# A change to a kernel

A Trainium2 kernel in raw Bass. Each change is traced through the code before it is run; then its result is given, and at the end why.

## The inputs

From the reference program:

~~~python
D_MODEL = 1024
BATCH = 1
SEQ = 256
DEPTH = 1
DEC_BATCH = 8
DEC_SEQ = 1
PAST_LEN = 1024
PAGE_SIZE = 128
HEAD_DIM = 64
D_ATTN = D_MODEL // 2
N_HEADS = D_ATTN // HEAD_DIM
N_KV_HEADS = N_HEADS // 4
GROUP = N_HEADS // N_KV_HEADS
WINDOW = 128
ATTN_BLOCK = 128
ROT_DIM = HEAD_DIM // 4
ROPE_THETA = 500000.0
D_RNN = D_MODEL - D_ATTN
N_RNN_BLOCKS = 8
RNN_BLOCK_W = D_RNN // N_RNN_BLOCKS
CONV_WIDTH = 4
LRU_C = 8.0
D_MIX = D_ATTN + D_RNN
KV_W = N_KV_HEADS * HEAD_DIM
D_IN = D_ATTN + 2 * KV_W + 2 * D_RNN
N_EXPERTS = 32
TOP_K = 4
D_FF_EXPERT = D_MODEL
SWIGLU_LIMIT = 7.0
SWIGLU_ALPHA = 1.702
MOE_BLOCK = 128
EPS = 1e-6
kernel_name = "hymba_swa_sink_rglru_moe_step"
~~~

The reference program's inputs, by name, type and shape:

~~~text
x_prompt: float32 [1, 256, 1024]
x_sample: float32 [8, 1, 1024]
cache_k: float32 [1, 8, 128, 2, 64]
cache_v: float32 [1, 8, 128, 2, 64]
state_conv: float32 [1, 8, 3, 512]
state_h: float32 [1, 8, 512]
g_mix_norm: float32 [1, 1024]
w_in: float32 [1, 1024, 1792]
g_q_norm: float32 [1, 64]
g_k_norm: float32 [1, 64]
attn_sinks: float32 [1, 8]
conv_w: float32 [1, 4, 512]
conv_b: float32 [1, 512]
w_lru_a: float32 [1, 8, 64, 64]
b_lru_a: float32 [1, 8, 64]
w_lru_x: float32 [1, 8, 64, 64]
b_lru_x: float32 [1, 8, 64]
lru_lambda: float32 [1, 512]
g_attn_out: float32 [1, 512]
g_rnn_out: float32 [1, 512]
w_out: float32 [1, 1024, 1024]
g_ffn_norm: float32 [1, 1024]
w_router: float32 [1, 1024, 32]
b_router: float32 [1, 32]
w_gate_up: float32 [1, 32, 1024, 2048]
b_gate_up: float32 [1, 32, 2048]
w_down: float32 [1, 32, 1024, 1024]
b_down: float32 [1, 32, 1024]
~~~

## The kernel

This version passes the check below. Parts that the changes do not touch are left out, as marked.

~~~python
from contextlib import ExitStack
import concourse.bass as bass
from concourse import mybir
F32 = mybir.dt.float32
I32 = mybir.dt.int32
U32 = mybir.dt.uint32
ALU = mybir.AluOpType
ACT = mybir.ActivationFunctionType
AX = mybir.AxisListType.X
P = 128
D = 1024
KT = D // P
# ... lines 13 to 15 left out
NT = 3
# ... lines 17 to 19 left out
HD = 64
NC = 4
DG = 512
E = 32
# ... lines 24 to 26 left out
CAP = 64
N_OVER = 16
ITEMS = E + N_OVER
PIECES = 6
GU = 4
SLOTS = 10
PIECE = 4 * FF
POS0 = 4096
EPS = 1e-6
SCALE = HD ** -0.5
LRU_C = 8.0
LIMIT = 7.0
ALPHA = 1.702
PAIRS = E // 2
ADDS = 8
EARLY = 1
BIAS = 12
ROUND = 5
PLACE = ((6, 7), (4, 5))
# ... lines 46 to 52 stand in the diff
R_CONV, R_H0, R_CW, R_CB, R_BA, R_BX, R_LAM, R_GR, R_GA, N_VROWS = 0, 24, 32, 36, 37, 38, 39, 40, 41, 42
def hybrid_layer(nc, a, o):
    ctx = ExitStack()
    with ctx:
        def sb(name, shape, dt=F32):
            return ctx.enter_context(nc.sbuf_tensor(name, shape, dt))
        def sem(name):
            return ctx.enter_context(nc.semaphore(name))
        EXTRA = 12222
        mem = sb("mem", [P, SLOTS * PIECE + EXTRA])
        ovi = sb("ovi", [1, 1 + N_OVER], I32)
        slot = [mem[:, PIECE * s:PIECE * s + PIECE] for s in range(SLOTS)]
        def beyond(n0, n):
            return mem[:, SLOTS * PIECE + n0:SLOTS * PIECE + n0 + n]
        small = beyond(64, 64)
        smx = beyond(128, 64).rearrange("p (a b) -> p a b", a=4)
        sink_p = beyond(202, 8)
        sink_s = beyond(210, 1)[0:64, :]
        gm = beyond(212, KT)
        gateT = beyond(0, T)[0:E, :]
        x_row = beyond(264, NT * D).rearrange("p (i n) -> p i n", i=NT)
        xg = x_row[:, 2, :]
        xq = beyond(3336, D // 4)
# ... lines 76 to 81 left out
        def cc(name, p0=0, p1=P):
            return beyond(*coff[name])[p0:p1, :]
        ident = cc("ident")
# ... lines 85 to 88 left out
        yT = beyond(3948, NC * T).rearrange("p (c t) -> p c t", c=NC)
        qk = beyond(5004, 5 * T).rearrange("p (c t) -> p c t", c=5)
        xc = beyond(6324, NC * T).rearrange("p (c t) -> p c t", c=NC)
        yg = xc
        xe = beyond(7380, NC * (3 + NP_)).rearrange("p (c t) -> p c t", c=NC)
        bd = beyond(8928, 8 * P).rearrange("p (a c n) -> p a c n", a=2, c=NC)
        kv_new = beyond(10916, 3 * P).rearrange("p (b n) -> p b n", b=3)
        vT = beyond(11300, T)
        wr = beyond(11564, KT * E).rearrange("p (k e) -> p k e", k=KT)
        brt = beyond(11820, E)
        qbd = beyond(11852, NS * 8).rearrange("p (b h) -> p b h", b=NS)
        vecg = beyond(11948, NC * N_VROWS + 10)
        vec = vecg[:, 0:NC * N_VROWS].rearrange("p (c r) -> p c r", c=NC)
        vg = vecg[:, NC * N_VROWS:]
        xs, ctmp, osum = (beyond(12126 + 32 * j, 32).rearrange("p (c b) -> p c b", c=NC) for j in range(3))
        ps = ctx.enter_context(nc.psum_tensor("ps", [P, 8, 512], F32))
# ... lines 105 to 115 left out
        xn_row = beyond(3948, 2 * WIDE).rearrange("p (i n) -> p i n", i=2)
        xnq = beyond(3948 + 2 * WIDE, D // 4 + 3)
        idxg = beyond(6264, 3)
        gft = beyond(6268, KT)
        g_sb = beyond(6324, DG)
        up_sb = beyond(6836, DG)
        act_sb = up_sb
        gated = beyond(7348, T)
        place_cols = beyond(7612, NT * ITEMS).rearrange("p (i m) -> p i m", i=NT)
        gate_cols = beyond(7756, NT * ITEMS).rearrange("p (i m) -> p i m", i=NT)
        chosen = beyond(7612, 2 * NT * ITEMS)
        xT_t = beyond(7900, KT * P)
        xT = xT_t.rearrange("p (k t) -> p k t", k=KT)
        bdf = beyond(8928, 8 * P)
        oh = bdf[:, 0:384]
        oht = bdf[:, 384:768]
        rt = bdf[:, 768:1024]
# ... lines 133 to 139 stand in the diff
        actT = g_sb.rearrange("p (j t) -> p j t", j=4)
        actT_first = xg[:, DG:D].rearrange("p (j t) -> p j t", j=4)
        LAST_PAIR = [(odd, j) for odd in range(2) for j in range(GU)] + [(odd, GU + h) for odd in range(2) for h in range(2)]
        w_out = [slot[3 - half].rearrange("p (c n) -> p c n", c=NC) for half in range(2)]
        scr = mem[:, 4 * PIECE:6 * PIECE]
        diag_x = [scr[:, P * i:P * i + P] for i in range(NT)]
        v0 = scr[0:KT, 384:512]
        ones_t = scr[:, 2200:2328]
        rb = scr[:, 2400:2400 + T]
        st10 = scr[0:10, 1400:1400 + T]
        v1 = scr[0:N_VROWS, 4096:4608]
        v2 = scr[0:10, 4608:4736]
        sqq = scr[:, 0:5 * T].rearrange("p (c t) -> p c t", c=5)
        p1_sb = scr[:, 0:2048].rearrange("p (h k) -> p h k", h=8)
        p0_sb = scr[:, 2048:3072].rearrange("p (h k) -> p h k", h=8)
        sq_a = scr[:, 0:NC * T].rearrange("p (c t) -> p c t", c=NC)
        sq_as = scr[:, 1100:1100 + P]
        pT = scr[:, 3072:6144].rearrange("p (g n) -> p g n", g=6)
        kc = scr[:, 6144:7168].rearrange("p (b n) -> p b n", b=NS)
        vc = scr[:, 7168:8192].rearrange("p (b n) -> p b n", b=NS)
        kcT = kc
        s_sb = scr[0:64, 6144:6273]
        s_nT = scr[:, 6280:6344]
        s_pT = scr[:, 6344:6408]
        s_dT = scr[0:NS, 6408:6472]
        s_dg = scr[0:64, 6472:6480]
        st0 = scr[0:3, 6480:6992]
        st1 = x_row[0:NS, 2, 0:512]
        st2 = x_row[0:9, 2, 512:1024]
        rs_a, rs_r = smx[:, 0, 0:NT], smx[:, 1, 0:NT]
        s_id = sem("ident_and_gmix_landed")
        s_con, s_vrow, s_kc, s_vc, s_bd, s_misc, s_wout, s_gf = map(
            sem, ("const_landed", "vrows_landed", "kcache_landed", "vcache_landed",
                  "gatew_landed", "misc_landed", "wout_landed", "gffn_landed"))
# ... lines 174 to 180 stand in the diff
        names = ("ss_x", "ms_x", "rstd_x", "diag", "rb_mm", "rb_cp", "sum_o", "ht_tr", "ht_cp", "proj", "proj_cp", "y_cp", "gelu", "kc_tr", "kc_cp", "v_ev", "v_tr", "v_cp", "sqqk", "msqk", "ivqk", "rsqk", "qn", "rotd", "sin",
                 "bcd", "roped", "conv", "lam_in", "lamexp", "sp", "gate", "gate_s", "av", "u2", "us", "rnn", "mixed",
                 "sq_o", "ms_o", "iv_o", "rs_o",
                 "scores", "masked", "neg_m", "exps", "pn", "p_tr", "p_cp", "p_cp2", "pv", "o_cp", "qbd_r",
                 "sc_t", "sc_cp", "sc_tr", "s_rd", "s_neg", "s_exp", "s_pn", "s_ptr", "s_pcp", "s_pv",
                 "kr_tr", "krow_cp", "st_tr", "st_cp", "out_a", "xmid_a", "out_r", "xq_in", "xq", "xq_tr",
                 "xq_cp", "xmid", "wr_g", "xn1", "ss_f", "ms_f", "rstd_f",
                 "xnt_tr", "xnt_cp", "xnt_cp2", "logit", "topd", "tope", "mask", "posd", "ovd", "gt_tr", "gt_cp")
        S = {n: sem(n) for n in names}
        s_kout, s_tok, s_bdn, s_hout, s_cout, s_wout_r = map(sem, ("kv_stored", "tokens_landed", "down_bias_landed", "h_stored",
                                                             "conv_stored", "wout_rnn_landed"))
# ... lines 192 to 197 stand in the diff
                  "results_placed", "results_added", "up_done", "outputs_stored"))
# ... lines 199 to 205 stand in the diff
        XBANK = (4, 6)
        block = ctx.enter_context(nc.Block())
        def counter():
            n = {}
            def up(s, k=1):
                n[s.name] = n.get(s.name, 0) + k
                return n[s.name]
            return up
        @block.sync
        def _(sp):
            xp = a["x_prompt"].rearrange("b t d -> (b t) d")
            xsm = a["x_sample"].rearrange("b t d -> (b t) d")
            for i in range(2):
                sp.dma_start(x_row[:, i, :], xp[P * i:P * i + P, :]).then_inc(s_x[i], 16)
            sp.dma_start(x_row[0:NS, 2, :], xsm).then_inc(s_x[2], 16)
            sp.dma_start(ident, a["const"][:, 0:P]).then_inc(s_id, 16)
            sp.dma_start(v0, a["g_mix_norm"].rearrange("l (k p) -> (l k) p", p=P)).then_inc(s_id, 16)
# ... lines 223 to 240 left out
            for j in range(1, len(CONST_GROUPS)):
                n0 = sum(GROUP_WIDTH[:j])
                sp.dma_start(beyond(con_at[j], GROUP_WIDTH[j]), a["const"][:, n0:n0 + GROUP_WIDTH[j]]).then_inc(s_con, 16)
            def load_piece(s, e, j):
                if j < GU:
                    src = w_gu[bass.ds(e * D + j * 2 * P, 2 * P), :].rearrange("(p t) n -> p t n", t=2)
                    sp.dma_start(slot[s].rearrange("p (t n) -> p t n", t=2), src).then_inc(s_slot[s], 16)
                else:
                    src = w_dn[bass.ds(e * FF + (j - GU) * 4 * P, 4 * P), :].rearrange("(p t) n -> p t n", t=4)
                    sp.dma_start(slot[s].rearrange("p (t n) -> p t n", t=4), src).then_inc(s_slot[s], 16)
# ... lines 251 to 253 left out
                sp.dma_start(w_out[0][64 * g:64 * g + 64, :, :],
                             a["w_out"][0, 256 * g:256 * g + 256, :].rearrange("(c d) n -> d c n", d=HD)
                             ).then_inc(s_wout, 16)
            sp.dma_start(w_out[1], a["w_out"][0, DG:D, :].rearrange("(c p) n -> p c n", p=P)).then_inc(s_wout_r, 16)
            for i in range(2):
                load_first(i)
            sp.wait_ge(S["proj"], 14)
            load_first(6)
            load_first(7)
            sp.wait_ge(S["pv"], 2)
            sp.wait_ge(S["ms_o"], 1)
            load_first(4)
            sp.wait_ge(S["s_pv"], 1)
            sp.wait_ge(s_cout, 32)
            load_first(5)
            sp.wait_ge(S["out_a"], 5)
            load_first(3)
# ... lines 271 to 279 stand in the diff
            sp.wait_ge(S["out_r"], 5)
            load_first(2)
            sp.wait_ge(S["logit"], NT)
            load_first(9)
            turn = ROUND * 2 * PIECES
            with sp.Fori(0, 2) as u:
                for n in range(turn):
                    x, j = divmod(SLOTS + n, PIECES)
                    sp.wait_ge(m_used, u * turn + (n + 1))
                    load_piece(n % SLOTS, u * (2 * ROUND) + x, j)
            sp.wait_ge(S["ovd"], 1)
            sp.dma_start(bias_dn, a["b_down"][0]).then_inc(s_bdn, 16)
            for i in range(2 * turn + SLOTS, (E - 2) * PIECES):
                sp.wait_ge(m_used, i - SLOTS + 1)
                load_piece(i % SLOTS, i // PIECES, i % PIECES)
            for i, (odd, j) in enumerate(LAST_PAIR, (E - 2) * PIECES):
                sp.wait_ge(m_used, i - SLOTS + 1)
                if i < E * PIECES - 1:
                    load_piece(i % SLOTS, E - 2 + odd, j)
                else:
                    src = w_dn[E * FF - 4 * P:E * FF, :].rearrange("(p t) n -> p t n", t=4)
                    dst = slot[i % SLOTS].rearrange("p (t n) -> p t n", t=4)
                    sp.dma_start(dst[:, 0:2, :], src[:, 0:2, :]).then_inc(s_slot[i % SLOTS], 16)
                    sp.dma_start(dst[:, 2:4, :], src[:, 2:4, :]).then_inc(s_last, 16)
            n_over = sp.value_load(ovi[0:1, 0:1], min_val=0, max_val=N_OVER // 2)
            with sp.If(n_over > 0):
                with sp.Fori(0, n_over) as m:
                    sp.wait_ge(m_used, m * (2 * PIECES) + E * PIECES)
                    for odd in range(2):
                        e = sp.value_load(ovi[0:1, bass.ds(m * 2 + 1 + odd, 1)], min_val=0, max_val=E - 1)
                        for j in range(PIECES):
                            again, s = divmod(PIECES * odd + j, SLOTS)
# ... lines 312 to 315 left out
            done = (PAIRS - 1) * ADDS
# ... lines 317 to 332 left out
        def _(pool):
# ... lines 334 to 351 left out
            pool.dma_start(brt[:, :], a["b_router"].to_broadcast([P, E])).then_inc(s_misc, 16)
            pool.dma_start(sink_p[:, :], a["attn_sinks"].to_broadcast([P, 8])).then_inc(s_misc, 16)
# ... lines 354 to 374 left out
            def per_channel(r):
                return vec[:, :, r:r + 1].to_broadcast([P, NC, NS])
            pool.wait_ge(s_misc, 16 * 11)
            pool.wait_ge(S["ht_cp"], 9)
            then(pool.tensor_tensor(wr[:, :, :], wr[:, :, :], vg[:, 2:2 + KT, None].to_broadcast([P, KT, E]), ALU.mult),
# ... lines 380 to 400 left out
            def sum_squares(n, sq, sqs):
# ... lines 402 to 404 left out
                then(pool.tensor_copy(sqs.rearrange("p (j s) -> p j s", s=NS),
                                      sq[:, 0, None, NP_:T].to_broadcast([P, P // NS, NS])), "sum_o")
# ... lines 407 to 414 left out
        def _(act):
# ... lines 416 to 434 left out
            for k in range(NT):
# ... lines 436 to 574 left out
            exp_top(0)
            exp_top(1)
            exp_top(2)
            def copy_rows(g, half):
                act.wait_ge(m_xg, 2 * g + (half + 1))
                act.activation(xg[:, 512 * half:512 * half + 512].rearrange("p (b n) -> p b n", b=2), ps[:, 4 + 2 * half:6 + 2 * half, 0:256],
                               ACT.Copy).then_inc(m_xr, 1)
            def copy_x(g, half):
                act.wait_ge(m_xtr, 2 * g + (half + 1))
                for j in range(4):
                    kt = 4 * half + j
                    act.activation(xT[:, kt, :], ps[:, XBANK[half], P * j:P * j + P], ACT.Copy,
                                   scale=gft[:, kt:kt + 1]).then_inc(m_xT, 1)
            def sigmoid(q, odd):
                act.wait_ge(m_g, q + 1)
                act.activation(sig_sb[odd], g_sb, ACT.Sigmoid, scale=ALPHA).then_inc(m_sig, 1)
            def copy_act(q, dst=actT):
# ... lines 592 to 608 stand in the diff
                copy_act(p * 2 + 1)
                if ahead:
                    copy_x(p + 1, 0)
                    copy_x(p + 1, 1)
            act.wait_ge(s_hout, 32)
            act.wait_ge(s_cout, 32)
            copy_rows(0, 0)
            copy_rows(0, 1)
            act.wait_ge(s_gf, 16)
            copy_x(0, 0)
            copy_x(0, 1)
# ... lines 620 to 626 stand in the diff
            copy_act(E - 2, actT_first)
            sigmoid(E - 1, 1)
            copy_act(E - 1)
            act.wait_ge(m_used, PIECES * E)
# ... lines 631 to 644 stand in the diff
            def then(ins, name=None):
                s = S[name] if name else s_dve
                n = up(s)
                ins.then_inc(s, 1)
                dve.wait_ge(s, n)
            def inv(dst, src, scale):
                then(dve.tensor_scalar(dst, src, scale, EPS, ALU.mult, ALU.add))
            def mean_x(k):
                i = SEQ[k]
                dve.wait_ge(S["ss_x"], k + 1)
                r = slice(0, ROWS[i])
                inv(small[r, 4 + i:5 + i], small[r, i:i + 1], 1.0 / D)
                then(dve.reciprocal(small[r, 4 + i:5 + i], small[r, 4 + i:5 + i]), "ms_x")
            def diag(k):
                i = SEQ[k]
                dve.wait_ge(S["rstd_x"], k + 1)
                r = slice(0, ROWS[i])
                then(dve.tensor_scalar(diag_x[i][r, 0:ROWS[i]], ident[r, 0:ROWS[i]], small[r, 8 + i:9 + i], None,
# ... lines 663 to 694 left out
            cosb = cc("cos")[:, None, :].to_broadcast([P, 5, T])
            sinb = cc("sin")[:, None, :].to_broadcast([P, 5, T])
# ... lines 697 to 709 left out
            maskb = cc("mask")[:, None, :].to_broadcast([P, 8, 256])
# ... lines 711 to 726 left out
            def over_sums(n, pt, w_):
# ... lines 728 to 731 left out
                then(dve.tensor_tensor(pt[:, :, :], pt[:, :, :], sums[:, :, None].to_broadcast([P, 8, w_]), ALU.mult),
# ... lines 733 to 748 left out
            then(dve.tensor_scalar(small[:, 28:32], acc, -LRU_C / 2, None, ALU.mult), "sp")
            dve.wait_ge(S["sc_tr"], 1)
            then(dve.tensor_tensor(s_dg[:, :], ps[0:64, 6, 64:72], cc("diag", 0, 64), ALU.mult))
# ... lines 752 to 766 left out
            then(dve.tensor_scalar(s_dg[:, :], cc("diag", 0, 64), s_sb[:, 128:129], None, ALU.mult), "s_pn")
# ... lines 768 to 772 left out
            def attn_gain(n):
                return vec[:, :, R_GA:R_GA + 1].to_broadcast([P, NC, n])
# ... lines 775 to 823 left out
            inverse(rs_a, ps[:, 1, 0:NT], "iv_o")
# ... lines 825 to 831 left out
            inverse(rs_r, ps[:, 1, 8:8 + NT], "iv_o")
# ... lines 833 to 856 left out
            lg = rt[:, 64:160].rearrange("p (i e) -> p i e", i=NT)
            mx8 = rt[:, 0:24].rearrange("p (i k) -> p i k", i=NT)
            ix8 = rt[:, 24:48].bitcast(U32).rearrange("p (i k) -> p i k", i=NT)
            ex = rt[:, 48:60].rearrange("p (i k) -> p i k", i=NT)
            ixf, gt = (rt[:, 160 + 12 * j:172 + 12 * j].rearrange("p (i k) -> p i k", i=NT) for j in range(2))
            sm = rt[:, 220:223]
            msk = oht[:, 0:96].rearrange("p (i e) -> p i e", i=NT)
            ohv = oh.rearrange("p (i k e) -> p i k e", i=NT, k=TK)
            def top4(k):
# ... lines 866 to 871 left out
                then(dve.tensor_tensor(ex[:, i, :], mx8[:, i, 0:4], mx8[:, i, 0:1].to_broadcast([P, TK]),
# ... lines 873 to 875 left out
                then(dve.tensor_tensor(ohv[:, i], cc("iota")[:, None, :].to_broadcast([P, TK, E]),
                                       ixf[:, i, :, None].to_broadcast([P, TK, E]), ALU.is_equal))
                if i == 2:
                    then(dve.tensor_scalar(ohv[:, i], ohv[:, i], cc("valid"), None, ALU.mult))
                then(dve.tensor_reduce(msk[:, i, :], ohv[:, i].rearrange("p k e -> p e k"), AX, ALU.add), "mask")
            def gates(k):
# ... lines 882 to 886 left out
                then(dve.tensor_tensor(ohv[:, i], ohv[:, i], gt[:, i, :, None].to_broadcast([P, TK, E]), ALU.mult))
                then(dve.tensor_reduce(gate_cols[:, i, 0:E], ohv[:, i].rearrange("p k e -> p e k"), AX, ALU.add))
            def places(k):
# ... lines 890 to 894 left out
                dve.tensor_tensor(oneh[:, i, :].rearrange("p (a s) -> p a s", a=2),
                                  cc("slot")[:, None, :].to_broadcast([P, 2, CAP]),
                                  place_cols[:, i, 0:2, None].to_broadcast([P, 2, CAP]),
# ... lines 898 to 903 left out
            add_r(1, 0, 3)
            copy_f(0)
            mean_f(0)
            add_r(1, 1, 4)
            dve.wait_ge(S["out_r"], 5)
            add_quarters(4, rs_r, "xq")
            mean_f(1)
            top4(0)
            copy_q()
            top4(1)
            mean_f(2)
            places(0)
            places(1)
            top4(2)
            places(2)
            for k in range(NT):
                gates(k)
# ... lines 921 to 926 stand in the diff
                                  place_cols[:, :, bass.ds(g * 2, 2)][:, :, :, None].to_broadcast([P, NT, 2, CAP]),
                                  ALU.is_equal).then_inc(m_oh, 1)
                put_gates(bass.ds(g * 2, 2))
            cnt, ext, incl, excl = rt[:, 64:96], rt[:, 96:128], rt[:, 128:160], oh[:, 0:E]
            dve.wait_ge(S["posd"], NT + 1)
            then(dve.tensor_copy(cnt, ps[:, 3, 0:E]))
            exps, nth = rt[:, 160:160 + N_OVER], rt[:, 176:176 + N_OVER]
            m8 = oh[:, 128:128 + 8 * E].rearrange("p (m e) -> p m e", e=E)
            sel8 = oht[:, 0:8 * E].rearrange("p (m e) -> p m e", e=E)
            def over_e(row):
                return row[:, None, :].to_broadcast([P, 8, E])
            def over_counts():
                then(dve.tensor_scalar(ext, cnt, float(CAP), None, ALU.is_gt))
                for j in range(2, -(-T // CAP)):
                    then(dve.scalar_tensor_tensor(out=ext, in0=cnt, scalar=float(CAP * j), in1=ext,
                                                  op0=ALU.is_gt, op1=ALU.add))
                then(dve.tensor_tensor_scan(incl, ext, ext, 0.0, ALU.add, ALU.bypass))
                then(dve.tensor_tensor(excl, incl, ext, ALU.subtract))
            def over_half(h):
                r8 = slice(8 * h, 8 * h + 8)
                m_b = cc("iota")[:, r8, None].to_broadcast([P, 8, E])
                then(dve.tensor_tensor(m8, over_e(incl), m_b, ALU.is_le))
                then(dve.tensor_reduce(exps[:, r8], m8, AX, ALU.add))
                then(dve.tensor_tensor(sel8, over_e(cc("iota")), exps[:, r8, None].to_broadcast([P, 8, E]),
                                       ALU.is_equal))
                then(dve.tensor_tensor(m8, sel8, over_e(excl), ALU.mult))
                then(dve.tensor_reduce(nth[:, r8], m8, AX, ALU.add))
                then(dve.tensor_tensor(nth[:, r8], nth[:, r8], cc("iota")[:, r8], ALU.subtract))
                then(dve.tensor_scalar(nth[:, r8], nth[:, r8], float(CAP), -float(CAP), ALU.mult, ALU.add))
                for i in range(NT):
                    for t in (place_cols, gate_cols):
                        then(dve.tensor_tensor(m8, sel8, over_e(t[:, i, 0:E]), ALU.mult))
                        then(dve.tensor_reduce(t[:, i, E + 8 * h:E + 8 * h + 8], m8, AX, ALU.add))
                    then(dve.tensor_tensor(place_cols[:, i, E + 8 * h:E + 8 * h + 8], place_cols[:, i, E + 8 * h:E + 8 * h + 8],
                                           nth[:, r8], ALU.add))
            def over_list():
                ov = rt[0:1, 192:193 + N_OVER]
                twice = rt[0:1, 210:210 + N_OVER // 2]
                then(dve.tensor_scalar(twice, cc("iota", 0, 1)[:, 0:N_OVER // 2], 2.0, None, ALU.mult))
                then(dve.tensor_scalar(twice, twice, incl[0:1, E - 1:E], None, ALU.is_lt))
# ... lines 967 to 972 stand in the diff
            def place_gates(p):
                dve.wait_ge(m_idx, p + 1)
                for a_ in range(2):
                    r = slice(64 * a_, 64 * a_ + 64)
                    dve.tensor_scalar(gated[r, :], tokens[r, :], idxg[r, 0:1], idxg[r, 1 + a_:2 + a_], ALU.is_equal,
                                      ALU.mult).then_inc(m_gated, 1)
            def add(n):
                dve.wait_ge(m_pl, 3 * n + 1)
                for j in range(4):
                    r = slice(32 * j, 32 * j + NS)
                    dve.tensor_tensor(xq[r, :], xq[r, :], ps[r, 0, 0:256], ALU.add).then_inc(m_add, 1)
                for i in range(2):
                    dve.wait_ge(m_pl, 3 * n + (i + 2))
                    for h in range(2):
                        half = x_row[:, i, 512 * h:512 * h + 512]
                        dve.tensor_tensor(half, half, ps[:, PLACE[i][h], :], ALU.add).then_inc(m_add, 1)
            def activate(q, odd):
# ... lines 990 to 998 left out
                dve.wait_ge(m_sig, q + 1)
                dve.tensor_tensor(act_sb, up_sb, sig_sb[odd], ALU.mult).then_inc(m_act, 1)
            def copy_y(q, odd):
                dve.wait_ge(m_used, PIECES * q + PIECES)
                for n in range(2):
                    dve.tensor_copy(y_sb[n][64 * odd:64 * odd + 64, :], ps[64 * n:64 * n + 64, 0, :]).then_inc(m_ysb, 1)
            def pair(p, ahead, between=(), first=False):
                if ahead:
                    choose(p + 1)
                activate(p * 2, 0)
                if not first:
                    dve.wait_ge(m_add, ADDS * p - ADDS)
                    add(p - 1)
                copy_y(p * 2, 0)
                place_gates(p)
                for part in between:
# ... lines 1015 to 1020 stand in the diff
                if not first:
                    dve.wait_ge(m_add, ADDS * p)
            dve.wait_ge(S["gt_tr"], 1)
            dve.tensor_copy(idxg, ps[:, 7, 256:259]).then_inc(m_idx, 1)
            dve.wait_ge(s_tok, 16)
            pair(0, True, (over_counts, lambda: over_half(0)), first=True)
            pair(1, True, (lambda: over_half(1), over_list))
            with dve.Fori(2, PAIRS - 1) as p:
                pair(p, True)
            activate(E - 2, 0)
            dve.wait_ge(m_add, ADDS * (PAIRS - 2))
            add(PAIRS - 2)
            place_gates(PAIRS - 1)
            activate(E - 1, 1)
            dve.wait_ge(m_used, PIECES * E - 2)
            for n in range(2):
                dve.tensor_copy(y_sb[n][0:64, :], ps[64 * n:64 * n + 64, 0, :]).then_inc(m_ysb, 1)
            dve.wait_ge(m_used, PIECES * E)
            dve.tensor_copy(y_sb[0][64:128, :], ps[0:64, 3, :]).then_inc(m_ysb, 1)
            dve.wait_ge(m_add, ADDS * (PAIRS - 1))
# ... lines 1041 to 1046 stand in the diff
            dve.wait_ge(m_add, ADDS * n_over + ADDS * (PAIRS - 1))
            add(n_over + PAIRS - 1)
        @block.tensor
        def _(pe):
            def transpose(out, in_, k):
                return pe.transpose(out, in_, ident[0:k, 0:k])
            pe.wait_ge(s_id, 32)
            transpose(ps[:, 6, 0:KT], v0, KT)
            def h_block(n, kt):
                for i in range(NT):
                    r = slice(0, ROWS[i])
                    pe.wait_ge(s_x[i], 16)
                    mm = transpose(ps[:, n % 2, P * i:P * i + ROWS[i]], x_row[r, i, P * kt:P * kt + P], ROWS[i])
                mm.then_inc(S["ht_tr"], 1)
            def vectors(n):
                pe.wait_ge(s_vrow, 16 * 15)
                for c in range(NC):
# ... lines 1064 to 1077 left out
            pe.wait_ge(S["diag"], NT)
            for i in range(NT):
# ... lines 1080 to 1103 left out
            for c in range(5):
                pe.wait_ge(S["sqqk"], c + 1)
                mm = pe.matmul(ps[0:10, 0, 0:T], cc("ind10")[:, 10 * c:10 * c + 10], sqq[:, c, :],
                               start=(c == 0), stop=(c == 4))
            mm.then_inc(S["msqk"], 1)
            for c in range(5):
                pe.wait_ge(S["qn"], c + 1)
                mm = pe.matmul(ps[:, 2 + c, 0:T], cc("rot"), qk[:, c, :], start=True, stop=True)
# ... lines 1112 to 1119 left out
            for c in range(5):
                for g in range(2):
                    pick = ident[0:10, 2 * c + g:2 * c + g + 1].to_broadcast([10, HD])
                    mm = pe.matmul(ps[64 * g:64 * g + 64, 2 + c, 0:T], pick, st10, start=True, stop=True)
# ... lines 1124 to 1235 left out
            def mean_squares(sq, sqs, col, name):
                for i in range(NT):
                    lhs = sqs if i == 2 else sq[:, 0, P * i:P * i + P]
                    mm = pe.matmul(ps[:, 1, col + i:col + i + 1], lhs, cc("mean"), start=True, stop=True)
# ... lines 1240 to 1300 left out
            pe.matmul(ps[:, 3, 16:17], cc("same"), small[:, 38:39], start=True, stop=True).then_inc(S["xq_tr"], 1)
            logits_sample()
            msk = oht[:, 0:96].rearrange("p (i e) -> p i e", i=NT)
            def count_before(i):
                for j in range(i + 1):
                    if i != j:
                        lhs = cc("ones", 0, ROWS[j])
                    else:
                        lhs = cc("trq" if i == 2 else "tri", 0, ROWS[j])
# ... lines 1310 to 1343 left out
            for j in range(NT):
                mm = pe.matmul(ps[:, 3, 0:E], cc("ones", 0, ROWS[j]), msk[0:ROWS[j], j, :],
                               start=(j == 0), stop=(j == NT - 1))
# ... lines 1347 to 1353 left out
                    mm = gather_tile(j, 1, True)
                    if j % 2:
                        mm.then_inc(m_xg, 1)
            def x_transposes(g, half):
                pe.wait_ge(m_xr, 2 * g + (half + 1))
                pe.sem_inc(m_passed, 1)
                for j in range(4):
                    c = 512 * half + 2 * P * (j // 2) + j % 2
                    mm = transpose(ps[:, XBANK[half], P * j:P * j + P], xg[:, c:c + 2 * P - 1:2], P)
                mm.then_inc(m_xtr, 1)
            def slot_sums():
                for i in range(NT):
                    r = slice(0, ROWS[i])
                    pe.matmul(ps[:, 7, 256:259], oneh[r, i, :], (xnq[r, D // 4:] if i == 2 else xn_row[r, i, D:WIDE]), start=(i == 0), stop=(i == NT - 1))
            def first_gates():
                pe.wait_ge(m_oh, NT + 2)
                slot_sums()
# ... lines 1371 to 1377 stand in the diff
                    total = -(-(E * PIECES - s) // SLOTS)
                    pe.wait_ge(s_slot[s], r * (32 if s < 2 * PIECES - SLOTS else 16) + 16 * (total + again + 1))
                else:
                    pe.wait_ge(s_slot[s], r * (16 * ROUND * 2 * PIECES // SLOTS) + 16 * (again + 1))
                return slot[s]
            def piece_last(odd, j):
                return (E - 2) * PIECES + LAST_PAIR.index((odd, j))
            def gate_up(p, r, odd, pieces, over=False, first=False):
                for kt in range(KT):
                    if first:
                        pe.wait_ge(m_xT, kt + 1)
                    if first and kt == 4:
                        first_gates()
                    if kt % 2 == 0:
                        w = landed(r, pieces + kt // 2, over)
                    for n in range(2):
                        for h in range(2):
                            c = 2048 * (kt % 2) + 1024 * h + 512 * n
                            mm = pe.matmul(ps[64 * h:64 * h + 64, 1 + n, :], xT[:, kt, 64 * odd:64 * odd + 64],
# ... lines 1397 to 1409 stand in the diff
                for j in range(4):
                    mm = transpose(ps[:, 3, P * j:P * j + P], act_sb[:, j:j + 4 * P - 3:4], P)
                mm.then_inc(m_atr, 1)
            def down(p, r, odd, pieces, over, ahead=False):
                pe.wait_ge(m_aT, p * 2 + (odd + 1))
                for h in range(2):
                    w = landed(r, pieces + GU + h, over)
                    for j in range(4):
                        for n in range(2):
                            mm = pe.matmul(ps[64 * n:64 * n + 64, 0, :], actT[:, j, 64 * h:64 * h + 64],
                                           w[:, 1024 * j + 512 * n:1024 * j + 512 * n + 512],
                                           start=(h == 0 and j == 0), stop=(h == 1 and j == 3))
                    mm.then_inc(m_used, 1)
                    if ahead and h == 0:
                        x_transposes(p + 1, 1)
            down_biases = [bias_dn[:, 512 * n:512 * n + 512] for n in range(2)]
            def place_quarters(biases=False):
                terms = [(gated, y_sb)] + ([(gateT, down_biases)] if biases else [])
# ... lines 1428 to 1433 left out
            def place_half(i, h, biases=False):
                return pe.matmul(ps[:, PLACE[i][h], :], gated[:, P * i:P * i + P], y_sb[h], start=True, stop=not biases)
            def place_bias(i, h):
                return pe.matmul(ps[:, PLACE[i][h], :], gateT[:, P * i:P * i + P], down_biases[h], start=False, stop=True)
            def pair(p, r, i, ahead, first=False, biases=False, over=False):
                if not first:
                    pe.wait_ge(m_xT, p * KT + KT)
                gate_up(p, r, 0, i, over, first)
                pe.wait_ge(m_idx, p + 1)
                if first:
                    act_transposes(p * 2)
                else:
                    pe.wait_ge(m_ysb, p * 4)
                    pe.wait_ge(m_gated, p * 2)
                    if biases:
                        pe.wait_ge(s_bdn, 16)
                        pe.wait_ge(S["gt_cp"], 1)
                    pe.sem_inc(m_passed, 1)
                    place_quarters(biases)
                    place_half(0, 0, biases)
                    mm = place_half(0, 1, biases)
                    if biases:
                        place_bias(0, 0)
                        mm = place_bias(0, 1)
                    mm.then_inc(m_pl, 1)
                    place_half(1, 0, biases)
                    act_transposes(p * 2)
                    mm = place_half(1, 1, biases)
                    if biases:
                        place_bias(1, 0)
                        mm = place_bias(1, 1)
                    mm.then_inc(m_pl, 1)
                    pe.wait_ge(m_add, p * ADDS - 4)
                down(p, r, 0, i, over)
                gate_up(p, r, 1, i + PIECES, over)
                if ahead:
                    pe.wait_ge(m_oh, p * 3 + (NT + 5))
                    if not first:
                        pe.wait_ge(m_add, p * ADDS)
                    pe.sem_inc(m_passed, 1)
                    gather()
                act_transposes(p * 2 + 1)
                if ahead:
                    x_transposes(p + 1, 0)
                pe.wait_ge(m_ysb, p * 4 + 2)
                down(p, r, 1, i + PIECES, over, ahead)
            def down_last(odd, h, lhs, bank):
                w = landed(0, piece_last(odd, GU + h), False)
                for j in range(4):
                    if odd and h and j == 2:
# ... lines 1484 to 1489 left out
            def pair_last():
                p = PAIRS - 1
# ... lines 1492 to 1511 left out
            def gather_first(g):
                pe.wait_ge(m_oh, g * 3 + (NT + 2))
# ... lines 1514 to 1520 left out
            for p in range(EARLY):
                pair(p, 0, 2 * PIECES * p, True, first=(p == 0))
            with pe.Fori(0, 2) as r:
                for p in range(EARLY, EARLY + ROUND):
                    pair(r * ROUND + p, r, 2 * PIECES * p, True)
            for p in range(EARLY + 2 * ROUND, PAIRS - 1):
                pair(p, 0, 2 * PIECES * p, True, biases=(p == BIAS))
            pe.wait_ge(S["ovd"], 1)
            n_over = pe.value_load(ovi[0:1, 0:1], min_val=0, max_val=N_OVER // 2)
            pair_last()
            with pe.If(n_over > 0):
                with pe.Fori(0, n_over) as m:
                    gather_first(m + PAIRS)
                    pair(m + PAIRS, m, 0, False, over=True)
            pe.wait_ge(m_ysb, n_over * 4 + 4 * PAIRS)
            pe.wait_ge(m_gated, n_over * 2 + 2 * PAIRS)
# ... lines 1537 to 1542 left out
def constants(np):
    c = {n: np.zeros((P, w), np.float32) for n, w in CONST_SIZES}
    i = np.arange(P)
    c["ident"][i, i] = 1
    for n in range(5):
        c["ind10"][i, 10 * n + 2 * n + i // HD] = 1.0 / HD
    c["mean"][:] = 1.0 / DG
    for g in (0, HD):
        for d in range(8):
            c["rot"][g + d + 8, g + d] = -1
            c["rot"][g + d, g + d + 8] = 1
    pos = np.concatenate([np.arange(NP_), np.full(NS, 1024)]).astype(np.float32)
    inv_f = np.float32(500000.0) ** (-np.arange(0, 16, 2, dtype=np.float32) / np.float32(16))
    ang = (pos[:, None] * inv_f[None, :]).astype(np.float32)
    c["cos"][:] = 1
    for g in (0, HD):
        for b in (0, 8):
            c["cos"][g + b:g + b + 8] = np.cos(ang).T
            c["sin"][g + b:g + b + 8] = np.sin(ang).T
    c["mask"][:, 0:P] = np.where(i[None, :] >= i[:, None], 0, -1e30)
    c["mask"][:, P:] = np.where(i[None, :] <= i[:, None], 0, -1e30)
    c["iota"][:] = np.arange(E)
# ... lines 1565 to 1572 stand in the diff
    c["slot"][:] = POS0 + np.arange(CAP)[None, :]
    c["tok"][:] = np.arange(NT)[None, :] * P + i[:, None]
    c["tok"][:, 2] = NP_ + i % 32
    con = np.concatenate([c[n] for n, _ in CONST_SIZES], axis=1)
    tokens = np.zeros((P, T), np.float32) + np.arange(T, dtype=np.float32)
    return {"const": con, "tokens": tokens}
_INS = ["x_prompt", "x_sample", "cache_k", "cache_v", "state_conv", "state_h", "g_mix_norm", "w_in", "g_q_norm",
        "g_k_norm", "attn_sinks", "conv_w", "conv_b", "w_lru_a", "b_lru_a", "w_lru_x", "b_lru_x", "lru_lambda",
        "g_attn_out", "g_rnn_out", "w_out", "g_ffn_norm", "w_router", "b_router", "w_gate_up", "b_gate_up",
        "w_down", "b_down"]
_OUTS = [("y_prompt", (1, 256, 1024)), ("y_sample", (8, 1, 1024)),
         ("new_k_prompt", (1, 1, 128, 2, 64)), ("new_v_prompt", (1, 1, 128, 2, 64)),
         ("new_conv_prompt", (1, 1, 3, 512)), ("new_h_prompt", (1, 1, 512)),
         ("new_k_sample", (1, 8, 128, 2, 64)), ("new_v_sample", (1, 8, 128, 2, 64)),
         ("new_conv_sample", (1, 8, 3, 512)), ("new_h_sample", (1, 8, 512))]
def kernel(**inputs):
    import numpy as _np
# ... lines 1590 to 1604 left out
~~~

## The check

Each version is built for the chip and then run in the instruction-level simulator with its race detector on. The run must end, and the outputs must be finite and agree with the reference within bounds. A version can fail by a data race, a semaphore race, a deadlock, NaN or inf, wrong values, a read of memory that it has not written, or a refusal by the build. The simulator fills memory that was never written with NaN and refuses most reads of bytes that still belong to an earlier tile.

## Change 1, to the kernel above

~~~diff
--- before.py
+++ after.py
@@ -46,7 +46,7 @@
 CONST_GROUPS = [[("ident", 128)],
                 [("ind10", 50), ("rot", 128), ("cos", T), ("sin", T), ("mask", 256)],
                 [("diag", NS), ("mean", 1), ("valid", 1)],
-                [("selb", 2 * 64), ("slot", CAP), ("iota", E), ("tok", NT)],
+                [("slot", CAP), ("iota", E), ("tok", NT)],
                 [("tri", P), ("ones", P), ("same", P), ("trq", P)]]
 CONST_SIZES = [c for group in CONST_GROUPS for c in group]
 GROUP_WIDTH = [sum(w for _, w in group) for group in CONST_GROUPS]
@@ -133,7 +133,7 @@
         bias_dn = bdf[0:E, :]
         y_sb = [beyond(9952 + DG * j, DG) for j in range(2)]
         b_gu_t = beyond(10976, DG)
-        b_gu = [[b_gu_t[64 * odd + 32 * n:64 * odd + 32 * n + 2, :] for n in range(2)] for odd in range(2)]
+        picks = beyond(3840, 8).rearrange("p (odd b) -> p odd b", odd=2)
         oneh = beyond(11564, NT * P).rearrange("p (i s) -> p i s", i=NT)
         tokens = beyond(11948, T)
         sig_sb = [xg[:, 0:DG], xT_t[:, 0:DG]]
@@ -174,7 +174,7 @@
         s_x = [sem(f"x_landed{i}") for i in range(NT)]
         s_win = [sem(f"win_landed{k}") for k in range(KT)]
         s_slot = [sem(f"slot_landed{j}") for j in range(SLOTS)]
-        s_bgu = [sem(f"gu_bias_landed{j}") for j in range(2)]
+        s_bgu = sem("gu_biases_landed")
         s_zero = sem("zeroed")
         s_last = sem("last_half_piece_landed")
         s_dve, s_act, s_pool = sem("dve_step"), sem("act_step"), sem("pool_step")
@@ -192,6 +192,7 @@
         m_used, m_gu, m_g, m_sig, m_act, m_atr, m_aT, m_ysb, m_xg, m_xT = map(
             sem, ("slot_used", "gateup_done", "g_done", "sigmoid_done", "act_done", "act_transposed", "actT_copied",
                   "y_copied", "rows_gathered", "xT_copied"))
+        m_pick = sem("bias_rows_picked")
         m_xr, m_xtr = map(sem, ("rows_copied", "rows_transposed"))
         m_idx, m_gated, m_oh, m_pl, m_add, m_up, s_out = map(
             sem, ("slots_known", "gates_placed", "pair_chosen",
@@ -199,7 +200,6 @@
         m_passed, sp_passed = sem("pe_waits_passed"), sem("sp_waits_passed")
         w_gu = a["w_gate_up"].rearrange("l e k n -> (l e k) n")
         w_dn = a["w_down"].rearrange("l e k n -> (l e k) n")
-        bgu_v = a["b_gate_up"].rearrange("l e (h n c) -> n (l e h) c", h=2, n=2)
         GBANK = (0, 2, 3, 4, 5, 0, 2, 3)
         LBANK = (0, 2, 1)
         QBANK = (4, 5, 6, 7)
@@ -271,9 +271,8 @@
             sp.wait_ge(S["st_tr"], 3)
             load_first(8)
             sp.wait_ge(s_kout, 16 * 7)
-            for odd in range(2):
-                for n in range(2):
-                    sp.dma_start(b_gu[odd][n], bgu_v[n][2 * odd:2 * odd + 2, :]).then_inc(s_bgu[odd], 16)
+            for b in range(4):
+                sp.dma_start(b_gu_t[E * b:E * b + E, :], a["b_gate_up"][0][:, DG * b:DG * b + DG]).then_inc(s_bgu, 16)
             sp.dma_start(tokens, a["tokens"][:, :]).then_inc(s_tok, 16)
             sp.dma_start(gft.rearrange("p (k t) -> p k t", t=2),
                          a["g_ffn_norm"][0].rearrange("(k p t) -> p k t", p=P, t=2)).then_inc(s_gf, 16)
@@ -592,17 +591,10 @@
                 act.wait_ge(m_atr, q + 1)
                 act.activation(dst[:, :, :], ps[:, 3, :].rearrange("p (j t) -> p j t", j=4),
                                ACT.Copy).then_inc(m_aT, 1)
-            def bias_gu(odd, e):
-                for n in range(2):
-                    act.dma_start(b_gu[odd][n], bgu_v[n][bass.ds(e * 2, 2), :]).then_inc(s_bgu[odd], 16)
-            def pair(p, ahead, biases):
+            def pair(p, ahead):
                 sigmoid(p * 2, 0)
-                if biases:
-                    bias_gu(0, p * 2 + 2)
                 copy_act(p * 2)
                 sigmoid(p * 2 + 1, 1)
-                if biases:
-                    bias_gu(1, p * 2 + 3)
                 if ahead:
                     copy_rows(p + 1, 0)
                     copy_rows(p + 1, 1)
@@ -620,7 +612,7 @@
             act.wait_ge(S["gt_tr"], 1)
             act.activation(gateT, ps[0:E, 0, 0:T], ACT.Copy).then_inc(S["gt_cp"], 1)
             with act.Fori(0, PAIRS - 1) as p:
-                pair(p, True, True)
+                pair(p, True)
             act.wait_ge(S["ovd"], 1)
             n_over = act.value_load(ovi[0:1, 0:1], min_val=0, max_val=N_OVER // 2)
             sigmoid(E - 2, 0)
@@ -631,14 +623,11 @@
             act.activation(y_sb[1][64:128, :], ps[64:128, 3, :], ACT.Copy).then_inc(m_ysb, 1)
             with act.If(n_over > 0):
                 with act.Fori(0, n_over) as m:
-                    for odd in range(2):
-                        e = act.value_load(ovi[0:1, bass.ds(m * 2 + 1 + odd, 1)], min_val=0, max_val=E - 1)
-                        bias_gu(odd, e)
                     copy_rows(m + PAIRS, 0)
                     copy_rows(m + PAIRS, 1)
                     copy_x(m + PAIRS, 0)
                     copy_x(m + PAIRS, 1)
-                    pair(m + PAIRS, False, False)
+                    pair(m + PAIRS, False)
         @block.vector
         def _(dve):
             up = counter()
@@ -921,6 +910,8 @@
             then(dve.tensor_copy(xn_row[:, :, D], cc("tok")[:, 0:2]))
             then(dve.tensor_copy(xnq[:, D // 4:D // 4 + 1], cc("tok")[:, 2:3]))
             put_gates(slice(0, 2))
+            for odd in range(2):
+                dve.tensor_copy(picks[:, odd, :], ident[:, odd::E]).then_inc(m_pick, 1)
             slotb = cc("slot")[:, None, None, :].to_broadcast([P, NT, 2, CAP])
             def choose(g):
                 dve.tensor_tensor(oneh.rearrange("p i (a s) -> p i a s", a=2), slotb,
@@ -967,6 +958,9 @@
                 then(dve.tensor_reduce(ov[:, 0:1], twice, AX, ALU.add))
                 then(dve.tensor_scalar(ov[:, 1:], exps[0:1, :], float(E - 1), None, ALU.min))
                 then(dve.tensor_copy(ovi[:, :], ov), "ovd")
+            def pick(odd, e):
+                dve.tensor_copy(picks[:, odd, :], ident.rearrange("p (b e) -> p b e", b=4)[:, :, bass.ds(e, 1)][:, :, 0]
+                                ).then_inc(m_pick, 1)
             def slots_of(g):
                 dve.wait_ge(m_xr, g * 2 + 2)
                 dve.tensor_copy(idxg, ps[:, 7, 256:259]).then_inc(m_idx, 1)
@@ -1015,6 +1009,8 @@
                     part()
                 activate(p * 2 + 1, 1)
                 if ahead:
+                    for odd in range(2):
+                        pick(odd, p * 2 + (2 + odd))
                     dve.wait_ge(m_gated, 2 * p + 2)
                     slots_of(p + 1)
                 copy_y(p * 2 + 1, 1)
@@ -1041,6 +1037,9 @@
             n_over = dve.value_load(ovi[0:1, 0:1], min_val=0, max_val=N_OVER // 2)
             with dve.If(n_over > 0):
                 with dve.Fori(0, n_over) as m:
+                    for odd in range(2):
+                        e = dve.value_load(ovi[0:1, bass.ds(m * 2 + 1 + odd, 1)], min_val=0, max_val=E - 1)
+                        pick(odd, e)
                     choose(m + PAIRS)
                     slots_of(m + PAIRS)
                     pair(m + PAIRS, False)
@@ -1371,7 +1370,6 @@
                 for i in range(NT):
                     mm = transpose(ps[0:E, 0, P * i:P * i + ROWS[i]], gate_cols[0:ROWS[i], i, 0:E], ROWS[i])
                 mm.then_inc(S["gt_tr"], 1)
-            selb = cc("selb").rearrange("p (h m) -> p h m", h=2)
             def landed(r, i, over):
                 again, s = divmod(i, SLOTS)
                 if over:
@@ -1397,13 +1395,14 @@
                                            w[:, c:c + 512], start=(kt == 0), stop=False)
                     if kt % 2:
                         mm.then_inc(m_used, 1)
-                pe.wait_ge(s_bgu[odd], p * 32 + 32)
+                if first:
+                    pe.wait_ge(s_bgu, 64)
+                pe.wait_ge(m_pick, p * 2 + (odd + 1))
                 pe.sem_inc(m_passed, 1)
                 for n in range(2):
                     for h in range(2):
-                        row = 64 * odd + 32 * n
-                        mm = pe.matmul(ps[64 * h:64 * h + 64, 1 + n, :], selb[row:row + 2, h, :], b_gu[odd][n],
-                                       start=False, stop=True)
+                        row = picks[:, odd, 2 * h + n:2 * h + n + 1].to_broadcast([P, 64])
+                        mm = pe.matmul(ps[64 * h:64 * h + 64, 1 + n, :], row, b_gu_t, start=False, stop=True)
                 mm.then_inc(m_gu, 1)
             def act_transposes(q):
                 pe.wait_ge(m_act, q + 1)
@@ -1565,8 +1564,6 @@
     c["tri"][:] = i[:, None] < i[None, :]
     c["ones"][:] = 1
     c["diag"][:] = (i[:, None] // 8) == np.arange(NS)[None, :]
-    for h in range(2):
-        c["selb"][h::32, 64 * h:64 * h + 64] = 1
     c["same"][:] = i[:, None] % 32 == i[None, :] % 32
     c["trq"][:] = i[:, None] < i[None, :] % 32
     c["valid"][:, 0] = i % 32 < NS
~~~

### Trace

1. The hunks, in order.
 - Constants: `selb` (128 columns) leaves group 3, which shrinks from 227 to 99 columns.
 - Views: the `b_gu` row views go. `picks = beyond(3840, 8)` arrives as [P, 2, 4].
 - Semaphores: `s_bgu` goes from two to one, and `m_pick` is new, so the count is unchanged.
 - DRAM view: `bgu_v` goes.
 - sync: four DMAs fill all of `b_gu_t` (columns 10976 to 11488).
 - scalar: `bias_gu`, its DMAs and a `value_load` go, and `pair` loses an argument.
 - vector: two initial pick copies, `pick()`, its call in `pair`, and its call in the overflow loop.
 - tensor: `selb` goes, and the bias matmul into banks 1 and 2 takes K=128 with `picks` and `b_gu_t`.
 - `constants`: the `selb` fill goes.

2. Is the same bias selected? The old view `"l e (h n c) -> n (l e h) c"` puts (h, n) at column 1024h + 512n. The new DMA puts `a["b_gate_up"][0][:, DG*b:DG*b+DG]` in partitions 32b to 32b+31, so partition 32b+e holds block b of expert e. The matmul uses column `2 * h + n`, so b = 2h+n and the block starts at 1024h + 512n. `ident[:, 32b+e]` is one only at partition 32b+e. Each of the 64 output rows receives exactly that bias row, because the column is broadcast. Values agree.

3. Could the K=128 sum read NaN? The four DMAs cover partitions 0-31, 32-63, 64-95 and 96-127, 512 columns each. Every row is written, and the other 127 products are zero times finite biases. All four elements of each `picks[:, odd, :]` are copied. This closes on the four DMAs and the two initial copies.

4. Landing: `pe.wait_ge(s_bgu, 64)` asks for 4 × 16, the full count of every DMA on that semaphore, and the Trainium skill's DMA page says that only the full increment means landed. The wait sits under `if first`, and `first` is true only in gate_up(odd=0) of pair 0. Every later bias matmul follows it in the tensor program, and the buffer is never rewritten. That covers odd=1 and the later pairs.

5. `b_gu_t` now overwrites all partitions. Which older tenants does it touch? `kv_new` spans 10916-11300 and `vT` 11300-11564. The old DMAs wrote partitions 0-1, 32-33, 64-65 and 96-97 over the same 512 columns, after the same `sp.wait_ge(s_kout, 16 * 7)`. Both views hold data for 128 partitions, and any use spanning a quadrant start already met the old write. The seven stores complete only after `kv_new` has been produced, and that follows the `vT` transposes. Their exact lines are left out. Among printed views, `y_sb` ends at 9952+1024 = 10976 and `oneh` starts at 11564, so no later writer lands there.

6. Does `picks` at 3840-3848 collide? `x_row` ends at 264+3072 = 3336, `xq` at 3592, and `yT` and `xn_row` start at 3948. The gap 3592-3948 is 356 columns, and ident (128) plus the old group 3 (227) make 355. With ident at 3592 and group 3 at 3720, the new group ends at 3819 and `picks` lies in freed columns. `con_at` is left out, so this layout is a fit and not a proof. The other order would put ident at 3819 if the offsets stayed fixed, and that cannot be excluded from printed lines.

7. Counting `m_pick`. The initial copies bring it to 2. Pair 0 waits for 1 and 2. DVE pair(0) copies for e=2, 3 and reaches 4; PE pair 1 waits for 3 and 4. Middle trip p=7: DVE adds 17 and 18 for e=16, 17, and PE pair 8 waits for 17 and 18. Last trip p=14: e=30, 31, values 31 and 32; pair 15 needs `15*2+1` and `+2`, 31 and 32. Pair_last's calls are left out, but those are the values `gate_up` would ask for. Overflow m=0: DVE reaches 34 and PE pair 16 waits for 33 and 34. Only DVE increments, and its queue is strict FIFO, so each wait has one set of increments to meet it.

8. Write-after-read on `picks`: may DVE overwrite a column still in use? `pick` for both halves stands after `activate(p * 2 + 1, 1)`. The increment `mm.then_inc(m_gu, 1)` is on the last bias matmul, and matmuls complete in program order by the skill's TensorE page, so m_gu at 2p+2 means all eight reads of pair p are over. The `m_gu` wait lies in lines 990-998, left out; `activate` consumes banks 1 and 2, which that increment announces. In the overflow loop the pick follows `activate(E - 1, 1)` or the previous pair's second activate, with the same cover.

9. Deadlock: can PE wait for a pick that needs PE's later work? PE pair p needs the pick of DVE pair p-1. That pick follows activate(2p-1), which needs PE's gate_up of pair p-1, already issued. The DVE waits ahead of it (`m_add`, `m_used` for expert 2p-2, `m_idx`) also name earlier PE work. In pair(1) the `between` parts only delay it. The pick comes before `slots_of`, so no new wait precedes it. No cycle.

10. Operand rules. `picks` column `.to_broadcast([P, 64])` as a stationary operand has the form of `pick = ident[0:10, ...].to_broadcast([10, HD])`, already used as lhsT. Both inputs start at partition 0 in fp32, outputs are 512 fp32 per bank on 64 partitions, and `start=False` accumulates on columns written by the kt loop. `pick` reads with dim 0 as partitions, step 32 elements, and a register offset like `place_cols[:, :, bass.ds(g * 2, 2)]`. `odd::E` gives 4 elements, matching the destination. Each copy has one SBUF input, so the quadrant hang condition cannot arise.

11. Removed code. ACT's `bias_gu` carried no waits, so only its DMAs vanish, and `act.wait_ge(S["ovd"], 1)` remains before `n_over`. On DVE, `ovi` was written under `then(..., "ovd")`, whose wait precedes the new `value_load`. No printed reader of `selb`, `b_gu`, `bgu_v` or `bias_gu` remains. The number of `pe.sem_inc(m_passed, 1)` is unchanged.

12. Weighing: no fault was found on the printed lines. The riskiest new access is the overwrite of `picks` during pair p, covered by `mm.then_inc(m_gu, 1)` and the activate before it. The residual doubt is the hidden `con_at` and the hidden users of `kv_new`. The version is expected to pass.

Verdict before the run: it passes the check (chance of passing: 87 in 100).

### Result

The version passed the check. It also gave the right result on a Trainium2 chip.

## Why change 1 passed

A near version failed with a data race:

~~~text
RaceCondition: Single-core race (core 0)
WRITE(mem) without proper synchronization with prior op WRITE(mem) which is DVE instruction #202, but this WRITE is only synchronized with DVE instructions through #201.
Prior Instruction I-2036 : DVE TensorCopy out=[dt.float32@mem_set+41088:[[53182, 128], [1, 4]]] in=[dt.float32@mem_set+44552:[[53182, 128], [32, 4]]]  update:S[bias_rows_picked]++1
Current Instruction I-1436 : ACT Activation wait:S[gt_tr]>=1 out=[dt.float32@mem_set+40960:[[53182, 32], [1, 264]]] in=[dt.float32@ps_set:[[4096, 32], [1, 264]], 0, 1, 0] func=ActivationFunctionType.Copy  update:S[gt_cp]++1
~~~

From that version to this one:

~~~diff
--- before.py
+++ after.py
@@ -134,5 +134,5 @@
         y_sb = [beyond(9952 + DG * j, DG) for j in range(2)]
         b_gu_t = beyond(10976, DG)
-        picks = beyond(128, 8).rearrange("p (odd b) -> p odd b", odd=2)
+        picks = beyond(3840, 8).rearrange("p (odd b) -> p odd b", odd=2)
         oneh = beyond(11564, NT * P).rearrange("p (i s) -> p i s", i=NT)
         tokens = beyond(11948, T)
~~~

The place most likely to break was where `picks` lives. It is written by the added loop over `dve.tensor_copy(picks[:, odd, :], ident[:, odd::E])` and must share bytes with nothing live. `picks = beyond(3840, 8)` ensures that, past the end of the shortened group 3 at 3819, if that group follows ident.

The near version had `picks = beyond(128, 8)`. By its message, `mem_set+40960` is `beyond(0)` and `mem_set+41088` is `beyond(128)`, so the DVE copy wrote columns 128 to 131. ACT's `act.activation(gateT, ps[0:E, 0, 0:T], ACT.Copy)` writes columns 0 to 263 on partitions 0 to 31, over those bytes. ACT waits only for `gt_tr`, which synchronizes it with DVE through #201, one short of the copy, #202. The message states that rule: the later write must be ordered after the earlier one. The likely reason is that the added copies stand after `put_gates(slice(0, 2))`, while the transposes behind `gt_tr` wait for `m_oh` and not for `m_pick`. At 3840 no `gateT` byte is shared, so that pair needs no order. Later overwrites of `picks` follow the second `activate`, and `mm.then_inc(m_gu, 1)` marks their last readers done.

The trace in hindsight. The forecast was right. Step 6 decided it, but rested on a guess because `con_at` is left out. The near message reads ident at `mem_set+44552`, and 44552 - 40960 = 3592, which settles its doubt about ident at 3819; the pass leaves no collision seen at 3840.

Step 9 is false where it says the waits "(`m_add`, `m_used` for expert 2p-2, `m_idx`) also name earlier PE work". `m_add` and `m_idx` are incremented by DVE's own `tensor_tensor` and `tensor_copy`; only `m_used` is PE's. The conclusion of no cycle stands.

Step 10 is wrong to conclude from "one SBUF input" that the quadrant hang cannot arise. By the Trainium skill's VectorE page, one input keeps the copy from being the first instruction of such a pair, but in a 2-port mode it can be the second. What excludes the hang is an absence of earlier vector instructions with two SBUF tensor inputs in different quadrants; the printed lines show none.

Steps 5, 7 and 8 leaned on left-out lines: users of `kv_new`, the calls in `pair_last`, and the wait in `activate`. The pass settles these for the checked run. Step 12 ranked the overwrite of `picks` above its placement.

To carry over. When a change adds a small buffer inside a hand-placed memory region, compare its columns with every view live then, including one written later by another engine such as `gateT`. For each overlap, check that the later writer is ordered after the new write and its last readers, and not just after something issued before it.
